# A change to a kernel

A Trainium2 kernel in raw Bass. Each change is traced through the code before it is run; then its result is given, and at the end why.

## The inputs

From the reference program:

~~~python
D_MODEL = 1024
BATCH = 1
SEQ = 256
DEPTH = 2
GRID_W = 64
CTX_LEN = 256
CHUNK = 128
NORM_EPS = 1e-6
ROPE_BASE = 10000.0
NEG_INF = -1e30
RET_HEADS = 4
RET_DK = 128
RET_DV = 256
RET_QK_W = RET_HEADS * RET_DK
RET_V_W = RET_HEADS * RET_DV
SSM_HEADS = 16
SSM_HEAD_DIM = 64
SSM_GROUPS = 2
SSM_STATE = 128
SSM_CONV = 3
SSM_INNER = SSM_HEADS * SSM_HEAD_DIM
SSM_BC_W = SSM_GROUPS * SSM_STATE
SSM_XBC_W = SSM_INNER + 2 * SSM_BC_W
ATT_HEADS = 8
ATT_KV_HEADS = 2
ATT_HEAD_DIM = 128
ATT_WINDOW = 128
ATT_BLOCK = 128
ATT_Q_W = ATT_HEADS * ATT_HEAD_DIM
ATT_KV_W = ATT_KV_HEADS * ATT_HEAD_DIM
N_BRANCH = 3
BRANCH_W = RET_V_W
D_FF = 2816
N_EXPERTS = 8
TOP_K = 2
MOE_BLOCK = 128
N_DENSE = (DEPTH + 1) // 2
N_MOE = DEPTH // 2
IN_SPLITS = (RET_QK_W, RET_QK_W, RET_V_W, RET_V_W, SSM_INNER, SSM_XBC_W, SSM_HEADS, ATT_Q_W, ATT_KV_W, ATT_KV_W, N_BRANCH * D_MODEL)
IN_W = sum(IN_SPLITS)
kernel_name = 'hybrid_ret_ssd_swa_moe_dit'
~~~

The reference program's inputs, by name, type and shape:

~~~text
x: float32 [1, 256, 1024]
c: float32 [1, 1024]
ctx: float32 [1, 256, 1024]
c_ctx: float32 [1024]
ada_w: float32 [2, 1024, 6144]
ada_b: float32 [2, 6144]
mix_norm_pre: float32 [2, 1024]
mix_norm_post: float32 [2, 1024]
ffn_norm_pre: float32 [2, 1024]
ffn_norm_post: float32 [2, 1024]
w_in: float32 [2, 1024, 10256]
ret_decay: float32 [2, 2, 4]
ssm_conv_w: float32 [2, 3, 1536]
ssm_conv_b: float32 [2, 1536]
ssm_dt_bias: float32 [2, 2, 16]
ssm_a_log: float32 [2, 2, 16]
ssm_d: float32 [2, 2, 16]
ssm_norm_w: float32 [2, 1024]
att_sink: float32 [2, 8]
w_branch: float32 [2, 3, 1024, 1024]
w_out: float32 [2, 1024, 1024]
ffn_w1: float32 [1, 1024, 2816]
ffn_w3: float32 [1, 1024, 2816]
ffn_w2: float32 [1, 2816, 1024]
moe_router: float32 [1, 1024, 8]
moe_w1: float32 [1, 8, 1024, 2816]
moe_w3: float32 [1, 8, 1024, 2816]
moe_w2: float32 [1, 8, 2816, 1024]
~~~

## The kernel

This version passes the check below. Parts that the changes do not touch are left out, as marked.

~~~python
from contextlib import ExitStack
import numpy as np
import concourse.bass as bass
from concourse import mybir
F32 = mybir.dt.float32
F32R = mybir.dt.float32r
ACT = mybir.ActivationFunctionType
ALU = mybir.AluOpType
AX = mybir.AxisListType
P = 128
D = 1024
KD = D // P
# ... lines 13 to 20 left out
RH, DK, DV = 4, 128, 256
SH, HD, SG, ST = 16, 64, 2, 128
HG = SH // SG
XBC = SH * HD + 2 * SG * ST
AH, KVH, AD = 8, 2, 128
# ... lines 26 to 92 left out
def program(nc, t, dump=lambda *a: None):
    ctx = ExitStack()
    with ctx:
# ... lines 96 to 136 left out
        hi_ready, lo_ready, unit_used = sem("hi_ready"), sem("lo_ready"), sem("unit_used")
        x_in = [sem("ctx_in"), sem("x_in")]
        params_in = sem("params_in")
        dve_step, act_step, pool_step = Steps(sem("dve_step")), Steps(sem("act_step")), Steps(sem("pool_step"))
# ... lines 141 to 189 left out
        def load_unit(sp, g):
            if g >= n_units:
                return
            if g >= 2:
                sp.wait_ge(lo_ready, g - 1)
# ... lines 195 to 202 left out
        def split_lo(eng, g):
            if g >= n_units:
                return
            eng.wait_ge(hi_ready, g + 1)
            eng.tensor_tensor(view(wlo, g), view(raw, g), view(whi, g).bitcast(F32), ALU.subtract).then_inc(lo_ready, 1)
# ... lines 208 to 211 left out
        def splits_lo(eng, name):
            a, b = span[name]
            for g in range(a + 2, b + 2):
                split_lo(eng, g)
# ... lines 216 to 219 left out
        def project(pe, g, banks, tiles, src=None):
            for u in range(2):
                pe.wait_ge(lo_ready, g + u + 1)
                w = [view(whi, g + u), view(wlo, g + u)]
                for k in range(4):
                    kk = 4 * u + k
                    for j, tile in enumerate(tiles):
# ... lines 227 to 229 left out
        def spread(col, n, m):
            return col.unsqueeze(2).to_broadcast([P, n, m])
# ... lines 232 to 248 left out
        def ada_part_rows(pe, out, g):
            pe.wait_ge(lo_ready, g + 1)
# ... lines 251 to 261 left out
        def ada_finish(dve, l, chunk, out):
            m = mods[l][:, 8 * chunk:8 * chunk + 8, :]
            dve_step(dve, dve.tensor_tensor(m, out.rearrange("p (f c) -> p f c", c=2),
                                            spread(col(l, "ada_b")[:, 8 * chunk:8 * chunk + 8], KD, 2), ALU.add))
            if chunk in (1, 4):
                gn = gains[l][:, chunk // 4, :, :]
                dve_step(dve, dve.tensor_scalar(gn, m, 1.0, None, ALU.add))
                dve_step(dve, dve.tensor_tensor(gn, gn, spread(col(l, "mix_pre" if chunk == 1 else "ffn_pre"), KD, 2), ALU.mult))
            if chunk in (2, 5):
                j = (chunk - 2) // 3
                dve_step(dve, dve.tensor_tensor(gains[l][:, 2 + j, :, :], m, spread(norm_cols[l][:, 8 * j:8 * j + 8], KD, 2), ALU.mult))
        def param_rows(eng, l, done):
# ... lines 274 to 277 left out
            for j, name in enumerate(("mix_norm_post", "ffn_norm_post", "ssm_norm_w")):
# ... lines 279 to 290 left out
        def setup():
# ... lines 292 to 298 left out
            with nc.Block() as block:
                @block.sync
                def _(sp):
# ... lines 302 to 304 left out
                    for j, src in enumerate((t["ctx"], t["x"])):
# ... lines 306 to 353 left out
        def other_params():
            turned = stage_sem("turned")
            with nc.Block() as block:
# ... lines 357 to 365 left out
                def _(pool):
                    for g in range(2):
                        split_lo(pool, g)
# ... lines 369 to 379 left out
        def norm(l, tiles, which):
# ... lines 381 to 387 left out
            with nc.Block() as block:
                @block.scalar
                def _(act):
# ... lines 391 to 396 left out
                    for d in range(KD):
# ... lines 398 to 401 left out
                        for s, (a, b, c) in enumerate(segs):
# ... lines 403 to 423 left out
                def _(pe):
                    pe.wait_ge(normed, n)
                    for d in range(KD):
                        for j, tile in enumerate(tiles):
# ... lines 428 to 430 left out
        def ssm_project(l):
            a0, b0 = span[f"ssm{l}"]
# ... lines 433 to 440 left out
            with nc.Block() as block:
# ... lines 442 to 469 left out
                        dve.wait_ge(acc_set, i + 1)
                        dve_step(dve, dve.scalar_tensor_tensor(o[:, :, 1:], s[:, :, :-1], cw[:, i:i + 1], o[:, :, 1:],
                                                               ALU.mult, ALU.add))
                        dve.scalar_tensor_tensor(o[:, :, :-1], s[:, :, 1:], cw[:, 24 + i:25 + i], o[:, :, :-1],
                                                 ALU.mult, ALU.add).then_inc(conv_done, 1)
                    dve.wait_ge(dt_sum, 1)
                    dve.tensor_copy(dtraw[:, :, :], ps[4][:, 0:NT * SH].rearrange("p (t h) -> p t h", h=SH))
                    for i in range(10):
                        dve.wait_ge(turned, i + 1)
                        out = xtok[:, :, i * P:(i + 1) * P] if i < 8 else btok[:, :, (i - 8) * P:(i - 7) * P]
                        dve.tensor_copy(out, ps[5 + i % 3][:, :].rearrange("p (t f) -> p t f", t=NT)).then_inc(turned_out, 1)
                @block.tensor
                def _(pe):
                    for n in range(3):
                        if n == 2:
                            pe.wait_ge(conv_done, 4)
                        for u in range(2):
                            g = a0 + 2 * n + u
                            pe.wait_ge(lo_ready, g + 1)
                            wh, wl = view(whi, g), view(wlo, g)
                            for k in range(4):
                                kk = 4 * u + k
                                for m in range(4):
                                    a = [wh[:, k, m * P:(m + 1) * P], wl[:, k, m * P:(m + 1) * P]]
                                    last = three(pe, ps[4 * (n % 2) + m][:, :], a, [h[:, kk, :] for h in hT],
                                                 kk == 0, kk == KD - 1)
                            last.then_inc(unit_used, 1)
                    g = a0 + 6
                    pe.wait_ge(lo_ready, g + 1)
                    pe.wait_ge(conv_done, 8)
                    for tile in range(NT):
                        for k in range(KD):
                            a = [h[:, k, tile * P:(tile + 1) * P] for h in hT]
                            last = three(pe, ps[4][:, tile * SH:(tile + 1) * SH], a,
                                         [view(whi, g)[:, k, :], view(wlo, g)[:, k, :]], k == 0, k == KD - 1)
                    last.then_inc(unit_used, 1)
                    pe.transpose(ps[5][:, 0:P], ident, ident).then_inc(dt_sum, 1)
                    for i in range(10):
                        pe.wait_ge(u_ready, i + 1)
                        if i >= 3:
                            pe.wait_ge(turned_out, i - 2)
                        for tile in range(NT):
                            last = pe.transpose(ps[5 + i % 3][:, tile * P:(tile + 1) * P],
                                                u_of(i)[:, tile * P:(tile + 1) * P], ident)
                        last.then_inc(turned, 1)
            end_stage()
        def ssm_tensors():
            bT = at("B_T", [P, SG, TOK], F32, work + 16384)
            cT = at("C_T", [P, SG, TOK], F32, work + 20480)
            btok = at("B_tok", [P, NT, SG * ST], F32, work + 24576)
            dtraw = at("dt_raw", [P, NT, SH], F32, work + 28672)
            xtok = at("x_tok", [P, NT, D], F32, outT_at)
            y = at("y_ssm", [P, NT, D], F32, work)
            return bT, cT, btok, dtraw, xtok, y
        ORDER = ([0, 1, 2, 3], [1, 0, 3, 2])
        def ssm_mix(l, tiles):
            a0, b0 = span[f"mod{l}"]
            ada_out, ada_turned = stage_sem("ada_out"), stage_sem("ada_turned")
            ada_row = at("ada_row", [4, 256], F32, merged_at)
            ada_chunks = MODULATIONS[l]
            def ada_cols(i):
                return ps[6][:, 256 + 16 * i:272 + 16 * i]
            bT, cT, btok, dtraw, xtok, y = ssm_tensors()
            p0 = work + 28672 + 256
            dtv, dta, tmp1, cums, exps = (at(f"ssm_{n}", [P, w], F32, p0 + o) for n, w, o in (
                ("dt", 128, 0), ("dta", 128, 512), ("tmp", 128, 1024), ("cum_tot", 256, 1536), ("expa", 32, 2560)))
            ecum, wst, dec, skip = (at(f"ssm_{n}", [P, w], F32, p0 + 2688 + o) for n, w, o in (
                ("ecum", 128, 0), ("w_state", 128, 512), ("decay", 128, 1024), ("skip", 16, 1536)))
            cbs = at("CB", [P, 2, P], F32, work + 34816)
            state = at("ssm_state", [P, 2, SG, 512], F32, work + 36864)
            xw = at("x_weighted", [P, 512], F32, work + 45056)
            part = at("y_part", [P, 2, 512], F32, work + 47104)
            seg = at("segments", [P, 2, 2, HG, P], F32, outT_at + 16384)
            hp = heads[l]
            def d4(a, d):
                return a[:, d * 64:(d + 1) * 64].rearrange("p (t h) -> p t h", h=SH)
            def hg(a, d, tile, g):
                b = d * 64 + tile * SH + g * HG
                return a[:, b:b + HG]
            def wide(a):
# ... lines 550 to 563 stand in the diff
                    pool.tensor_tensor(by_head(y[:, tile, g * 512:(g + 1) * 512]), by_head(xtok[:, tile, g * 512:(g + 1) * 512]),
                                       wide(skip[:, g * HG:(g + 1) * HG]), ALU.mult).then_inc(skipped, 1)
            def ada_copy(act, i):
                split_hi(act, a0 + i + 2)
                act.wait_ge(unit_used, a0 + i + 1)
                if i:
                    act.wait_ge(ada_turned, i)
                act.activation(ada_row[:, :], ps[6][0:4, 0:256], ACT.Copy).then_inc(ada_out, 1)
            with nc.Block() as block:
                @block.sync
                def _(sp):
                    loads(sp, f"mod{l}")
                @block.gpsimd
# ... lines 577 to 584 stand in the diff
                    act_step(act, act.activation(dta[:, :], tmp1[:, :], ACT.Exp, scale=-1.0))
                    act.activation(exps[:, :], hp[:, 40:72], ACT.Exp).then_inc(dt_act, 1)
                    act.wait_ge(dt_dve, 2)
                    act.activation(cums[:, 0:128], tmp1[:, :], ACT.Ln).then_inc(dt_act, 1)
                    act.wait_ge(cum_out, 1)
                    act.activation(ecum[:, :], cums[:, 0:128], ACT.Exp)
                    act.activation(dec[:, :], cums[:, 128:256], ACT.Exp)
                    act.activation(wst[:, :], wst[:, :], ACT.Exp).then_inc(exps_done, 1)
                    for n in range(len(jobs)):
                        act.wait_ge(seg_out, n + 1)
                        for d in range(2):
                            ins = act.activation(seg[:, n % 2, d, :, :], seg[:, n % 2, d, :, :], ACT.Exp)
                        ins.then_inc(seg_exp, 1)
                        ada_copy(act, n)
                    for i in range(len(jobs), b0 - a0):
                        ada_copy(act, i)
                @block.vector
                def _(dve):
                    for d in range(2):
                        bias = hp[:, 8 + 16 * d:24 + 16 * d].unsqueeze(1).to_broadcast([P, NT, SH])
                        dve_step(dve, dve.tensor_tensor(d4(dtv, d), dtraw[:, :, :], bias, ALU.add))
                    dve.scalar_tensor_tensor(tmp1[:, :], dtv[:, :], -1.0, dtv[:, :], ALU.mult, ALU.max).then_inc(dt_dve, 1)
                    dve.wait_ge(dt_act, 1)
                    dve.tensor_scalar(tmp1[:, :], dta[:, :], 1.0, None, ALU.add).then_inc(dt_dve, 1)
                    dve.wait_ge(dt_dve, 2)
                    dve_step(dve, dve.tensor_scalar(ecum[:, :], tmp1[:, :], -1.0, 1e-30, ALU.add, ALU.max))
                    dve_step(dve, dve.reciprocal(ecum[:, :], ecum[:, :]))
                    dve_step(dve, dve.tensor_tensor(ecum[:, :], ecum[:, :], dta[:, :], ALU.mult))
                    dve.wait_ge(dt_act, 2)
                    dve_step(dve, dve.tensor_tensor(ecum[:, :], ecum[:, :], cums[:, 0:128], ALU.mult))
                    dve_step(dve, dve.scalar_tensor_tensor(dtv[:, :], dtv[:, :], 0.0, ecum[:, :], ALU.max, ALU.add))
                    for d in range(2):
                        ea = exps[:, 16 * d:16 * d + 16].unsqueeze(1).to_broadcast([P, NT, SH])
                        ins = dve.scalar_tensor_tensor(d4(dta, d), d4(dtv, d), -1.0, ea, ALU.mult, ALU.mult)
                    ins.then_inc(dt_dve, 1)
                    dve.wait_ge(cum_sum, 1)
                    dve_step(dve, dve.tensor_copy(cums[:, :], ps[0][:, 0:256]))
                    dve.tensor_tensor(wst[:, :], cums[:, 128:256], cums[:, 0:128], ALU.subtract).then_inc(cum_out, 1)
                    dve.wait_ge(exps_done, 1)
                    dve_step(dve, dve.tensor_tensor(wst[:, :], wst[:, :], dtv[:, :], ALU.mult))
                    def segments(n):
                        tile, g = jobs[n]
                        s = seg[:, n % 2, :, :, :]
                        dve.wait_ge(seg_sum, n + 1)
                        for d in (1, 0):
                            if n >= 2 and d == 0:
                                dve.wait_ge(intra, n - 1)
                            for h in range(HG):
                                bank = ps[2 * d + h // 4]
                                cum = hg(cums, d, tile, g)[:, h:h + 1]
                                dve.scalar_tensor_tensor(s[:, d, h, :], bank[:, (h % 4) * P:(h % 4 + 1) * P], cum,
                                                         const("neg_low" if d == 0 else "neg_up"), ALU.subtract, ALU.add)
                        dve.tensor_copy(cbs[:, n % 2, :], ps[4][:, 0:P]).then_inc(seg_out, 1)
                    def mix(n):
# ... lines 639 to 647 stand in the diff
                    def add_intra(n):
                        tile, g = jobs[n]
                        yo = y[:, tile, g * 512:(g + 1) * 512]
                        dve.wait_ge(skipped, n + 1)
                        dve.wait_ge(intra, n + 1)
                        dve.tensor_tensor(yo, yo, ps[5 + 2 * (n % 2)][:, :], ALU.add).then_inc(intra_out, 1)
                    segments(0)
# ... lines 655 to 663 stand in the diff
                        tile = ORDER[d][s]
                        if s < NT - 1:
                            if n_up:
                                dve.wait_ge(update, n_up)
                            dve.tensor_tensor(by_head(xw[:, :]), by_head(xtok[:, tile, g * 512:(g + 1) * 512]),
                                              wide(hg(wst, d, tile, g)), ALU.mult).then_inc(weighted, 1)
                        if (s, d, g) in inters:
                            dve.wait_ge(inter, n_in + 1)
                            yo = y[:, tile, g * 512:(g + 1) * 512]
                            pt = part[:, n_in % 2, :]
                            dve_step(dve, dve.tensor_tensor(by_head(pt), by_head(ps[2 + n_in % 2][:, :]),
                                                            wide(hg(ecum, d, tile, g)), ALU.mult))
                            dve.tensor_tensor(yo, yo, pt, ALU.add).then_inc(inter_out, 1)
                            n_in += 1
                        if s < NT - 1:
                            st = state[:, d, g, :]
                            if s:
                                dve_step(dve, dve.tensor_tensor(by_head(st), by_head(st), wide(hg(dec, d, tile, g)), ALU.mult))
                            dve.wait_ge(update, n_up + 1)
                            if s:
                                dve.tensor_tensor(st, st, ps[n_up % 2][:, :], ALU.add).then_inc(update_out, 1)
# ... lines 685 to 690 stand in the diff
                @block.tensor
                def _(pe):
                    todo = list(range(b0 - a0))
                    def turn_row(i):
                        pe.wait_ge(ada_out, i + 1)
                        ada_turn(pe, ada_cols(i // ADA_U), ada_row, i % ADA_U).then_inc(ada_turned, 1)
                    def modulation():
                        if todo:
                            i = todo.pop(0)
                            if i:
                                turn_row(i - 1)
                            ada_part_rows(pe, ps[6][0:4, 0:256], a0 + i).then_inc(unit_used, 1)
                    pe.wait_ge(dt_dve, 3)
                    for d, tri in enumerate(("tri_f", "tri_b")):
                        pe.matmul(ps[0][:, 64 * d:64 * d + 64], const(tri), dta[:, 64 * d:64 * d + 64], start=True, stop=True)
                        last = pe.matmul(ps[0][:, 128 + 64 * d:192 + 64 * d], const("ones"), dta[:, 64 * d:64 * d + 64],
                                         start=True, stop=True)
                    last.then_inc(cum_sum, 1)
                    pe.wait_ge(cum_out, 1)
                    for n in range(len(jobs) + 2):
                        if n < len(jobs):
                            tile, g = jobs[n]
                            tok = slice(tile * P, (tile + 1) * P)
                            if n:
                                pe.wait_ge(seg_out, n)
                            pe.matmul(ps[4][:, 0:P], bT[:, g, tok], cT[:, g, tok], start=True, stop=True)
                            for d, tri in enumerate(("tri_f", "tri_b")):
                                for h in range(HG):
                                    w = hg(dta, d, tile, g)[:, h:h + 1].to_broadcast([P, P])
                                    last = pe.matmul(ps[2 * d + h // 4][:, (h % 4) * P:(h % 4 + 1) * P], w, const(tri),
                                                     start=True, stop=True)
                            last.then_inc(seg_sum, 1)
                        if n >= 2:
                            tile, g = jobs[n - 2]
                            pe.wait_ge(mixed, n - 1)
                            if n >= 4:
                                pe.wait_ge(intra_out, n - 3)
                            for h in range(HG):
                                c = (g * HG + h) * HD
                                last = pe.matmul(ps[5 + 2 * (n % 2)][:, h * HD:(h + 1) * HD],
                                                 seg[:, n % 2, 0, h, :], xtok[:, tile, c:c + HD], start=True, stop=True)
                            last.then_inc(intra, 1)
                        if n < len(jobs):
                            modulation()
                    n_up = n_in = 0
                    for s, d, g in steps:
                        modulation()
                        tile = ORDER[d][s]
                        if (s, d, g) in inters:
                            pe.wait_ge(update_out, 4 * (s - 1) + 2 * d + g + 1)
                            if n_in >= 2:
                                pe.wait_ge(inter_out, n_in - 1)
                            pe.matmul(ps[2 + n_in % 2][:, :], cT[:, g, tile * P:(tile + 1) * P], state[:, d, g, :],
                                      start=True, stop=True).then_inc(inter, 1)
                            n_in += 1
                        if s < NT - 1:
                            pe.wait_ge(weighted, n_up + 1)
                            if n_up >= 2:
                                pe.wait_ge(update_out, n_up - 1)
                            pe.matmul(ps[n_up % 2][:, :], btok[:, tile, g * ST:(g + 1) * ST], xw[:, :],
                                      start=True, stop=True).then_inc(update, 1)
                            n_up += 1
                    while todo:
                        modulation()
                    turn_row(b0 - a0 - 1)
            end_stage()
        def turn_to_outT(pe, src, tiles, f_range, ready, turned, parts):
            for f in f_range:
                if ready is not None:
                    pe.wait_ge(*ready(f))
                if f >= 8:
                    pe.wait_ge(parts, f - 7)
                for j, tile in enumerate(tiles):
                    last = pe.transpose(ps[f % 8][:, j * P:(j + 1) * P], src[:, tile, f * P:(f + 1) * P], ident)
                last.then_inc(turned, 1)
        def outT_hi(act, tiles, f, turned, hi_out, scale=1.0):
            lo, n = tiles[0] * P, len(tiles) * P
            act.wait_ge(turned, f + 1)
            act.activation(outT[0][:, f, lo:lo + n], ps[f % 8][:, 0:n], ACT.Identity if not isinstance(scale, float) else ACT.Copy,
                           scale=scale).then_inc(hi_out, 1)
# ... lines 771 to 775 left out
        def ssm_gate(l, tiles):
            a0, b0 = span[f"z{l}"]
# ... lines 778 to 785 left out
            with nc.Block() as block:
# ... lines 787 to 793 left out
                def _(act):
                    for g in range(SG):
# ... lines 796 to 802 left out
                        for j, tile in enumerate(tiles):
# ... lines 804 to 812 left out
                def _(dve):
                    for g in range(SG):
                        for j, tile in enumerate(tiles):
# ... lines 816 to 835 left out
        def merge(l, branch, tiles, first):
            a0, b0 = span[f"merge{branch}_{l}"]
# ... lines 838 to 841 left out
            with nc.Block() as block:
# ... lines 843 to 859 left out
                def _(dve):
                    for b in range(2):
                        dve.wait_ge(unit_used, a0 + 4 * b + 4)
                        for j, tile in enumerate(tiles):
# ... lines 864 to 913 left out
        def ret_project(l, q_tiles):
            a0, b0 = span[f"ret{l}"]
# ... lines 916 to 920 left out
            banks = [[4 * (n % 2) + j for j in range(len(b))] for n, b in enumerate(blocks)]
            with nc.Block() as block:
# ... lines 923 to 929 left out
                def _(act):
                    for n in range(4):
                        for u in range(2):
                            split_hi(act, a0 + 2 * n + u + 2)
                        if n >= 2:
                            act.wait_ge(unit_used, a0 + 2 * n + 2)
                            act.wait_ge(out, done[n - 1])
                            for j, tile in enumerate(blocks[n]):
# ... lines 938 to 945 left out
                def _(dve):
                    for n, (dst, table) in enumerate(((qtok, "rq"), (ktok, "rk"))):
                        dve.wait_ge(unit_used, a0 + 2 * n + 2)
                        for j, tile in enumerate(blocks[n]):
# ... lines 950 to 957 left out
                def _(pe):
# ... lines 959 to 963 left out
                    for i in range(2 * RH):
                        src, h, tiles = (qtok, i, q_tiles) if i < RH else (ktok, i - RH, ALL_TILES)
                        for j, tile in enumerate(tiles):
# ... lines 967 to 969 left out
        def ret_mix(l, tiles):
# ... lines 971 to 976 left out
            mix = at("ret_mix", [P, 2, RH * P], F32, work + 40960)
            logs, t1, t2 = small[:, 20:28], small[:, 28:36], small[:, 36:44]
            wts, gam = small[:, 48:80], small[:, 80:88]
            names = ("lg_dve", "lg_act", "exps_done", "decay_done", "scores", "mixed", "intra", "intra_out",
                     "weighted", "update", "update_out", "inter", "inter_out")
            (lg_dve, lg_act, exps_done, decay_done, scores, mixed, intra, intra_out,
# ... lines 983 to 988 left out
            with nc.Block() as block:
                @block.scalar
                def _(act):
# ... lines 992 to 1003 left out
                    act.activation(gam, logs, ACT.Exp, scale=float(P)).then_inc(exps_done, 1)
                    for j, tile in enumerate(tiles):
# ... lines 1006 to 1009 left out
                def _(dve):
# ... lines 1011 to 1016 left out
                    dve.wait_ge(exps_done, 1)
# ... lines 1018 to 1022 left out
                    for j, tile in enumerate(tiles):
                        dve.wait_ge(scores, j + 1)
                        dve.tensor_tensor(mix[:, j % 2, :], ps[j % 2][:, :], decay[:, :, :].rearrange("p h i -> p (h i)"),
                                          ALU.mult).then_inc(mixed, 1)
                    n_in = n_up = 0
                    for s, d in steps:
                        tile = ORDER[d][s]
                        if s < NT - 1:
                            if n_up:
                                dve.wait_ge(update, n_up)
                            dve.tensor_tensor(kw[:, :].rearrange("p (h e) -> p h e", h=RH),
                                              ktok[:, tile, :].rearrange("p (h e) -> p h e", h=RH),
                                              spread(w_of(d, d), RH, DK), ALU.mult).then_inc(weighted, 1)
                        if s > 0 and tile in tiles:
                            if n_in == 0:
                                dve.wait_ge(intra_out, 2 * n)
                            for b in range(2):
                                dve.wait_ge(inter, n_in + 1)
                                pt = part[:, b, :]
                                dve_step(dve, dve.tensor_tensor(pt.rearrange("p (h e) -> p h e", h=2),
                                                                ps[4 + b][:, :].rearrange("p (h e) -> p h e", h=2),
                                                                spread(w_of(2 + d, d)[:, 2 * b:2 * b + 2], 2, DV), ALU.mult))
# ... lines 1045 to 1059 left out
                def _(pe):
                    for j in range(n + 1):
                        if j < n:
                            tok = slice(tiles[j] * P, (tiles[j] + 1) * P)
                            if j >= 2:
                                pe.wait_ge(mixed, j - 1)
# ... lines 1066 to 1068 left out
                        if j >= 1:
                            tile = tiles[j - 1]
                            pe.wait_ge(mixed, j)
                            for b in range(2):
                                if j >= 2:
                                    pe.wait_ge(intra_out, 2 * (j - 2) + b + 1)
                                for h in (2 * b, 2 * b + 1):
                                    last = pe.matmul(ps[2 + b][:, (h % 2) * DV:(h % 2 + 1) * DV],
                                                     mix[:, (j - 1) % 2, h * P:(h + 1) * P],
# ... lines 1078 to 1102 left out
        def ret_gate(l, tiles):
            a0, b0 = span[f"g{l}"]
# ... lines 1105 to 1111 left out
            with nc.Block() as block:
# ... lines 1113 to 1139 left out
                def _(dve):
# ... lines 1141 to 1144 left out
                    for b in range(2):
                        for j, tile in enumerate(tiles):
# ... lines 1147 to 1167 left out
        def att_project(l, q_tiles):
            a0, b0 = span[f"att{l}"]
# ... lines 1170 to 1177 left out
            with nc.Block() as block:
# ... lines 1179 to 1196 left out
                def _(dve):
                    for n in range(3):
# ... lines 1199 to 1202 left out
                        for j, tile in enumerate(blocks[n]):
# ... lines 1204 to 1214 left out
                def _(pe):
                    for n in range(3):
# ... lines 1217 to 1220 left out
                        for i in range(turns[n], turns[n + 1]):
                            m = i - turns[n]
                            for j, tile in enumerate(blocks[n]):
# ... lines 1224 to 1226 left out
        def att_mix(l, tiles):
# ... lines 1228 to 1233 left out
            jobs = [(tile, kv) for tile in tiles for kv in range(KVH)]
# ... lines 1235 to 1239 left out
            with nc.Block() as block:
                @block.scalar
                def _(act):
                    for n in range(len(jobs) + 1):
                        if n < len(jobs):
                            w = keys(jobs[n][0]) * P
# ... lines 1246 to 1250 left out
                        if n:
                            tile, kv = jobs[n - 1]
# ... lines 1253 to 1256 left out
                def _(dve):
                    def maxima(n):
                        tile, kv = jobs[n]
# ... lines 1260 to 1275 left out
                    def normalize(n):
                        w = keys(jobs[n][0]) * P
# ... lines 1278 to 1283 left out
                    def tail(n):
                        tile, kv = jobs[n]
# ... lines 1286 to 1292 left out
                    for n, (tile, kv) in enumerate(jobs):
                        if n + 1 < len(jobs):
# ... lines 1295 to 1301 left out
                        if n + 1 < len(jobs):
# ... lines 1303 to 1305 left out
                    tail(len(jobs) - 1)
                @block.tensor
                def _(pe):
                    def score(n):
                        tile, kv = jobs[n]
# ... lines 1311 to 1319 left out
                    for n, (tile, kv) in enumerate(jobs):
                        nk = keys(tile)
                        if n + 1 < len(jobs):
# ... lines 1323 to 1339 left out
        def post_rows_pe(pe, l, which, conds, rows_sum, rows_out, banks):
            for i, c in enumerate(conds):
# ... lines 1342 to 1349 left out
        def post_rows_act(act, rows, conds, rows_sum, rows_out, banks):
            for i, c in enumerate(conds):
# ... lines 1352 to 1356 left out
        def post_norm_act(act, yb, tiles, ssq, junk, y_out, squared, roots):
            for j, tile in enumerate(tiles):
# ... lines 1359 to 1376 left out
        def out_project(l, tiles):
            a0, b0 = span[f"out{l}"]
# ... lines 1379 to 1386 left out
            with nc.Block() as block:
# ... lines 1388 to 1394 left out
                def _(act):
# ... lines 1396 to 1398 left out
                    for g in range(a0 + 2, b0 + 2):
# ... lines 1400 to 1402 left out
                def _(dve):
# ... lines 1404 to 1407 left out
                    for j, tile in enumerate(tiles):
# ... lines 1409 to 1420 left out
        def ffn_tensors():
            gT = [at(f"ffn_gT_{n}", [P, FT, TOK], F32R, outT_at + i * FT * TOK * 4) for i, n in enumerate(("hi", "lo"))]
            return gT, outT_at + 2 * FT * TOK * 4
        def ffn_up():
            a0, b0 = span["ffn_up"]
# ... lines 1426 to 1433 left out
            with nc.Block() as block:
                @block.sync
                def _(sp):
                    with sp.Fori(0, rounds - 2) as i:
                        for u, w in enumerate((w1, w3)):
                            g = a0 + 4 + u
                            sp.wait_ge(lo_ready, 2 * i + g - 1)
                            sp.dma_start(view(raw, g), w[:, :, bass.ds((i + 2) * 256, 256)]).then_inc(raw_loaded[g % 2], 16)
                    for g in range(b0, b0 + 4):
                        load_unit(sp, g)
                @block.gpsimd
                def _(pool):
                    with pool.Fori(0, rounds) as i:
                        for g in (a0 + 2, a0 + 3):
                            pool.wait_ge(hi_ready, 2 * i + g + 1)
                            pool.tensor_tensor(flat(wlo, g), flat(raw, g), flat(whi, g).bitcast(F32), ALU.subtract).then_inc(lo_ready, 1)
# ... lines 1450 to 1476 left out
                def _(pe):
                    with pe.Fori(0, rounds) as i:
                        for u in range(2):
                            g = a0 + u
                            pe.wait_ge(lo_ready, 2 * i + g + 1)
# ... lines 1482 to 1489 left out
        def ffn_down(l):
            a0, b0 = span["ffn_down"]
# ... lines 1492 to 1498 left out
            with nc.Block() as block:
# ... lines 1500 to 1506 left out
                def _(act):
                    post_rows_act(act, rows, [1, 0], rows_sum, rows_out, [0, 1, 2, 3])
                    for g in range(a0 + 2, b0 + 2):
# ... lines 1510 to 1512 left out
                def _(dve):
                    dve.wait_ge(unit_used, b0)
# ... lines 1515 to 1519 left out
                def _(pe):
                    post_rows_pe(pe, l, 1, [1, 0], rows_sum, rows_out, [0, 1, 2, 3])
                    pe.wait_ge(rows_out, 4)
                    for g in range(a0, b0):
                        pe.wait_ge(lo_ready, g + 1)
# ... lines 1525 to 1541 left out
        htok = [at(f"moe_h_{n}", [P, 2, D], F32R, M0 + 8192 * i) for i, n in enumerate(("hi", "lo"))]
# ... lines 1543 to 1565 left out
        def moe_route(l):
# ... lines 1567 to 1569 left out
            wr2 = [at(f"router_{n}", [P, KD, NE], F32R, work + 16640 + 256 * i) for i, n in enumerate(("hi", "lo"))]
# ... lines 1571 to 1582 left out
            with nc.Block() as block:
# ... lines 1584 to 1606 left out
                def _(dve):
# ... lines 1608 to 1637 left out
                        dve_step(dve, dve.tensor_tensor(cmp[:, j, 1, :], cmp[:, j, 1, :], const("before"), ALU.mult))
# ... lines 1639 to 1646 left out
                    dve_step(dve, dve.tensor_tensor(ex, ex, spread(ssum, 2, NE), ALU.mult))
# ... lines 1648 to 1659 left out
                def _(pe):
                    for i, cols_of_row in enumerate((gain, shift)):
# ... lines 1662 to 1686 left out
        def moe_experts():
            m = M0 + 17408 + 2 * D * 4
            xeT = [at(f"xe_T_{n}", [P, KD, P], F32R, m + 4096 * i) for i, n in enumerate(("hi", "lo"))]
            m += 8192
            gT = [at(f"moe_gT_{n}", [P, FT, P], F32R, m + FT * P * 4 * i) for i, n in enumerate(("hi", "lo"))]
# ... lines 1692 to 1700 left out
            ye = [at(f"moe_ye_{n}", [P, D], F32R, m + 12288 + 4096 * i) for i, n in enumerate(("hi", "lo"))]
# ... lines 1702 to 1754 left out
            def combine(pe, n, c):
# ... lines 1756 to 1758 left out
                for p, a in enumerate(ye):
# ... lines 1760 to 2018 left out
~~~

## The check

Each version is built for the chip and then run in the instruction-level simulator with its race detector on. The run must end, and the outputs must be finite and agree with the reference within bounds. A version can fail by a data race, a semaphore race, a deadlock, NaN or inf, wrong values, a read of memory that it has not written, or a refusal by the build. The simulator fills memory that was never written with NaN and refuses most reads of bytes that still belong to an earlier tile.

## Change 1, to the kernel above

~~~diff
--- before.py
+++ after.py
@@ -550,14 +550,16 @@
                 return spread(a, HG, HD)
             def by_head(a):
                 return a.rearrange("p (h e) -> p h e", h=HG)
-            names = ("skipped", "dt_act", "dt_dve", "cum_sum", "cum_out", "exps_done", "seg_sum", "seg_out", "seg_exp", "mixed",
+            names = ("skipped", "backward", "dt_act", "dt_dve", "cum_sum", "cum_out", "exps_done", "seg_sum", "seg_out", "seg_exp", "mixed",
                      "intra", "intra_out", "weighted", "update", "update_out", "inter", "inter_out")
-            (skipped, dt_act, dt_dve, cum_sum, cum_out, exps_done, seg_sum, seg_out, seg_exp, mixed,
+            (skipped, backward, dt_act, dt_dve, cum_sum, cum_out, exps_done, seg_sum, seg_out, seg_exp, mixed,
              intra, intra_out, weighted, update, update_out, inter, inter_out) = (stage_sem(s) for s in names)
             jobs = [(tile, g) for tile in tiles for g in range(SG)]
             steps = [(s, d, g) for s in range(NT) for d in range(2) for g in range(SG)]
             updates = [x for x in steps if x[0] < NT - 1]
             inters = [x for x in steps if x[0] > 0 and ORDER[x[1]][x[0]] in tiles]
+            def split_by_dve(g):
+                return len(jobs) + 4 <= g - a0 < b0 - a0 and (g - a0) % 2 == 1
             def skips(pool):
                 pool_step(pool, pool.tensor_tensor(skip[:, :], hp[:, 72:88], hp[:, 88:104], ALU.add))
                 for tile, g in jobs:
@@ -577,8 +579,18 @@
                 def _(pool):
                     split_lo(pool, a0 + 2)
                     skips(pool)
-                    for g in range(a0 + 3, b0 + 2):
-                        split_lo(pool, g)
+                    split_lo(pool, a0 + 3)
+                    for n, (tile, g) in enumerate(jobs):
+                        pool.wait_ge(seg_exp, n + 1)
+                        s = seg[:, n % 2, 1, :, :]
+                        pool.tensor_tensor(s, s, spread(hg(dtv, 1, tile, g), HG, P), ALU.mult).then_inc(backward, 1)
+                        if n + 1 < len(jobs):
+                            split_lo(pool, a0 + n + 4)
+                    for g in range(a0 + len(jobs) + 3, b0 + 2):
+                        if not split_by_dve(g):
+                            if split_by_dve(g - 1):
+                                pool.wait_ge(lo_ready, g)
+                            split_lo(pool, g)
                 @block.scalar
                 def _(act):
                     act.wait_ge(dt_dve, 1)
@@ -639,9 +651,9 @@
                         tile, g = jobs[n]
                         s = seg[:, n % 2, :, :, :]
                         dve.wait_ge(seg_exp, n + 1)
-                        for d in range(2):
-                            dt = spread(hg(dtv, d, tile, g), HG, P)
-                            dve_step(dve, dve.tensor_tensor(s[:, d, :, :], s[:, d, :, :], dt, ALU.mult))
+                        dt = spread(hg(dtv, 0, tile, g), HG, P)
+                        dve_step(dve, dve.tensor_tensor(s[:, 0, :, :], s[:, 0, :, :], dt, ALU.mult))
+                        dve.wait_ge(backward, n + 1)
                         dve_step(dve, dve.tensor_tensor(s[:, 0, :, :], s[:, 0, :, :], s[:, 1, :, :], ALU.add))
                         dve.tensor_tensor(s[:, 0, :, :], s[:, 0, :, :], cbs[:, n % 2, :].unsqueeze(1).to_broadcast([P, HG, P]),
                                           ALU.mult).then_inc(mixed, 1)
@@ -655,9 +667,9 @@
                     for n in range(len(jobs)):
                         if n + 1 < len(jobs):
                             segments(n + 1)
-                        mix(n)
                         if n:
                             add_intra(n - 1)
+                        mix(n)
                     add_intra(len(jobs) - 1)
                     n_up = n_in = 0
                     for s, d, g in steps:
@@ -685,6 +697,10 @@
                             else:
                                 dve.tensor_copy(st, ps[n_up % 2][:, :]).then_inc(update_out, 1)
                             n_up += 1
+                        unit = a0 + len(jobs) + 4 * s + 2 * d + g + 2
+                        if split_by_dve(unit):
+                            dve.wait_ge(lo_ready, unit)
+                            split_lo(dve, unit)
                     dve.wait_ge(ada_turned, b0 - a0)
                     for i, (la, c) in enumerate(ada_chunks):
                         ada_finish(dve, la, c, ada_cols(i))
~~~

### Trace

**Step 1. The hunks in order.**
- Names: a stage semaphore `backward` is added. `split_by_dve(g)` is true for odd `g - a0` from `len(jobs) + 4` up to below `b0 - a0`.
- Pool: units `a0+2` and `a0+3` are split around `skips`. A job loop then waits `seg_exp`, multiplies `seg[:, n % 2, 1]` by dt, increments `backward`, and splits `a0+n+4`. A last loop splits the remaining units, except those given to DVE.
- `mix(n)`: DVE scales only direction 0, then waits `backward >= n + 1`.
- DVE job loop: `add_intra(n - 1)` now precedes `mix(n)`.
- DVE step loop: a possible `wait_ge(lo_ready, unit)` and `split_lo(dve, unit)` are added.

**Step 2. The new Pool multiply.**
`s = seg[:, n % 2, 1, :, :]` is SBUF fp32, and `hg(dtv, 1, tile, g)` is SBUF [P, 8] spread to [P, 8, 128], which matches. GpSimd touches no PSUM here.
- Who writes `seg` before it? ACT's Exp does, and `ins.then_inc(seg_exp, 1)` sits on the second one (d = 1), which is the half Pool reads.
- Who writes `dtv`? DVE's `dve_step` ops do, before `dt_dve` reaches 3. PE waits for that before `cum_sum`, and `seg_out` and `seg_exp` follow. The read is ordered.
- Who overwrites `seg[n%2, 1]` next? `segments(n+2)` does on DVE, after `mix(n)`, which waited `backward >= n + 1`. That closes the WAR.

**Step 3. DVE reordering.**
`add_intra(n-1)` waits `intra >= n`, which is job n-1. PE issues that in its iteration n+1, after `mixed >= n`, which comes from `mix(n-1)` of the previous trip. The same iteration first needs `seg_out >= n + 1` for its score matmuls, already given by `segments(n)`. For n = 1: `mix(0)` is done, and PE iteration 2 needs `seg_out >= 2`, given by `segments(1)` in trip 0. No cycle arises here.

**Step 4. `lo_ready` with two incrementers.**
DVE waits `lo_ready >= unit` before splitting `unit`, so all earlier splits are in. Pool waits `lo_ready >= g` when g-1 belongs to DVE. With 8 jobs, Pool splits offset 11 and then 12. DVE's first is 13, waiting for a0+13 increments. Pool splits 14 after `lo_ready >= a0+14`. The increments form a chain.

Does the step loop reach every DVE unit? Its offsets run from `len(jobs) + 2` to `len(jobs) + 17`, so `b0 - a0` would have to be at most 26 for 8 jobs. `MODULATIONS` is left out, so this stays open.

**Step 5. What a split by Pool waits for.**
`split_lo` has `eng.wait_ge(hi_ready, g + 1)`, so ACT must have run `split_hi` of the same unit. In this stage ACT does that only in `ada_copy(act, i)`, with `split_hi(act, a0 + i + 2)`. Pool's split of `a0+n+4` therefore needs `ada_copy(n + 2)`.

The body of `split_hi` is left out. How many `whi` slots are there? In `ffn_up`, a `Fori` round consumes two units using fixed views (`for g in (a0 + 2, a0 + 3)`, and PE with `g = a0 + u`). The views must therefore repeat every two units, as `raw_loaded[g % 2]` also does. Unit g overwrites the `whi` slot of unit g-2, which PE reads. Any race-free `split_hi(g)` must follow the use of g-2, that is `unit_used >= g - 1`. The printed ACT waits before `split_hi(a0+i+2)` reach only `unit_used >= a0 + i`. The remaining order must therefore come from the hidden body, since the starting kernel is race-free.

So Pool's split of `a0+n+4` needs modulation n+2 finished on PE.

**Step 6. First and middle trips, 8 jobs.**
- n = 0: Pool multiplies job 0 and then wants the split of a0+4. That needs modulation 2, in PE iteration 2, after `mixed >= 1` (job 0). `mix(0)` needs `backward >= 1`, already given. ACT also passes `seg_out >= 3` from `segments(2)`, which DVE runs before `mix(1)`. Pool proceeds to job 1.
- n = 3: the split of a0+7 needs modulation 5, in PE iteration 5, after `mixed >= 4` (job 3), and `backward` is already 4. It also needs `segments(5)`, which DVE runs before `mix(4)`. This passes.
- n = 5: the split of a0+9 needs modulation 7, in PE iteration 7, after `mixed >= 6` (job 5). `backward` is 6. This passes.

**Step 7. The trip n = 6.**
Pool waits `seg_exp >= 7`, multiplies job 6 and raises `backward` to 7. The guard `if n + 1 < len(jobs)` is 7 < 8, so it issues `split_lo(pool, a0 + 10)`. That waits `hi_ready >= a0 + 11`.

ACT performs `split_hi(a0 + 10)` in `ada_copy(act, 8)`, the first call after its job loop. It may overwrite the slot of unit a0+8 only once PE has used that unit, `unit_used >= a0 + 9`.

Where is modulation 8? PE's job loop calls it only under `if n < len(jobs)`, giving indices 0 to 7. Index 8 comes at the first trip of `for s, d, g in steps`. Before that, PE must finish iterations 8 and 9. Iteration 9 has `n >= 2` and `pe.wait_ge(mixed, n - 1)`, so it waits `mixed >= 8`, which is job 7.

`mixed` reaches 8 only in `mix(7)`, behind `dve.wait_ge(backward, 8)`. `backward` reaches 8 only in Pool's trip n = 7, behind the blocked split in Pool's in-order stream.

The cycle is: Pool split a0+10, ACT `split_hi(a0+10)`, PE modulation 8, PE `mixed >= 8`, DVE `backward >= 8`, Pool.

**Step 8. Can another line open it?**
The guard `g >= n_units` does not skip the unit. If `b0 - a0` is above 8, unit a0+10 is at most b0+1, which the old Pool loop also split in this stage. If it were exactly 8, ACT would never split a0+10 here, and Pool would hang too. No other printed instruction increments `backward` or runs modulation 8. With 4 jobs the same happens at n = 2: the split of a0+6 needs modulation 4, behind `mixed >= 4`, which needs `backward >= 4`.

The old Pool stream could wait on a0+10 harmlessly, because DVE's mixing did not wait for `backward`.

**Step 9. Weighing.**
The new operands and the `seg` ordering hold. The `lo_ready` hand-over is ordered, with its coverage unseen. The cycle in step 7 does not depend on timing and comes before the step loop. It rests on the two-slot rotation shown by `ffn_up`. The forecast is that all four engines stop in the first `ssm_mix`, a deadlock.

Verdict before the run: it deadlocks (chance of passing: 4 in 100).

### Result

The version deadlocked.

~~~text
DeadlockException: Deadlock detected!
simulate(): machine quiescent with 12 timeline(s) still parked — deadlock:
  Core 0: PL waits for ACT, ACT waits for PE, PE waits for DVE, DVE waits for PL.
  The program has branches, so an instruction said to be still to come may never run.
  Core 0: PL is stuck at I-1271 (TensorTensor, kernel.py:207): hi_ready (Sem102) is 17 and must be >= 18. ACT I-1383 (Activation, kernel.py:202) would add 1, but ACT is stuck at it; 149 more instructions would add to it.
  Core 0: ACT is stuck at I-1383 (Activation, kernel.py:202): unit_used (Sem104) is 15 and must be >= 16. PE I-2296 (Matmult, kernel.py:253) would add 1, but comes 26 instructions after I-2268, where PE is stuck; 151 more instructions would add to it.
  Core 0: PE is stuck at I-2268 (EventSemaphore, just before kernel.py:746): mixed_4 (Sem159) is 7 and must be >= 8. DVE I-1733 (
~~~

## Trying a fix

Step 7 found this cycle. With a0 = 7, Pool's hi_ready >= 18 is the split of a0+10. ACT's unit_used >= 16 is modulation 8, and PE's mixed >= 8 is job 7. The last split inside the job loop must move behind the last backward increment.

~~~diff
--- before.py
+++ after.py
@@ -585,7 +585,7 @@
                         s = seg[:, n % 2, 1, :, :]
                         pool.tensor_tensor(s, s, spread(hg(dtv, 1, tile, g), HG, P), ALU.mult).then_inc(backward, 1)
-                        if n + 1 < len(jobs):
+                        if n + 2 < len(jobs):
                             split_lo(pool, a0 + n + 4)
-                    for g in range(a0 + len(jobs) + 3, b0 + 2):
+                    for g in range(a0 + len(jobs) + 2, b0 + 2):
                         if not split_by_dve(g):
                             if split_by_dve(g - 1):
~~~

With 8 jobs the last split inside the loop is a0+9, which needs modulation 7 and only mixed >= 6. Unit a0+10 follows backward 8, and every unit still has one splitter. Four jobs work the same way. The DVE splits then run for the first time: their lo_ready chain is ordered, but offsets past len(jobs) + 17 would be missed. The left-out MODULATIONS likely stays below that, a small risk. Chance of passing: 88 in 100.

The patched version passed the check.

The run confirms that moving unit a0+10 to the final loop cures the deadlock, and that every DVE split is reached; the patched version was not run on a chip. The change is otherwise kept whole. "must move" is too strong: PE could instead run modulation 8 in its iteration 8, where `mixed >= 7` suffices.

## Why change 1 failed

The rule comes from the code and the message: a split placed before a multiply must not need PE progress that the multiply gates. Before the change DVE scaled both directions itself, so Pool could wait on a split while the mixing went on.

The unsatisfiable waits would hang a chip too (not run); the Trainium skill's page on debugging hangs names such dependencies as a cause.

The trace in hindsight. Step 7 decided it, naming the same unit and the cycle through the same four engines. One number in step 4 is false: the step loop would also reach every DVE unit with `b0 - a0` at 27, because DVE takes only odd offsets and the highest would still be 25, so the bound for 8 jobs is 27 and not 26. The verdict does not rest on it. The result settles two things: the hidden `split_hi` body does wait for `unit_used >= g - 1`, which step 5 inferred from the two-slot views, and there are 8 jobs, since `mixed` stops at 7 of 8. Step 4 left open whether the step loop reaches every DVE unit, because `MODULATIONS` is not printed; the failing run stopped before that loop. The patched version keeps that code and ran to the end, so every DVE unit is reached.

To carry over. When an engine that prefetches or splits weights also takes over a step of the main computation, check for each such split which consumer progress it needs, and whether that progress waits for a later instruction in the same in-order stream, especially in the last trips where the consumer's loop changes.
